# A change to a kernel

A Trainium2 kernel in Tile. Each change is traced through the code before it is run; then its result is given, and at the end why.

## The inputs

From the reference program:

~~~python
D_MODEL = 1024
BATCH = 1
SEQ = 1024
DEPTH = 1
CHUNK = 64
N_MEM = 256
HEAD_DIM = 64
D_MIX = D_MODEL
FOX_HEADS = D_MIX // 2 // HEAD_DIM
CHK_HEADS = D_MIX // 2 // HEAD_DIM
D_FOX = FOX_HEADS * HEAD_DIM
D_CHK = CHK_HEADS * HEAD_DIM
LEFT_CHUNKS = 8
BAND = (LEFT_CHUNKS + 1) * CHUNK
MAX_REL = 128
N_REL = 2 * MAX_REL + 1
Q_BLOCK = 128
MEM_HEADS = 4
MEM_HEAD_DIM = D_MODEL // MEM_HEADS
D_FF = 4 * D_MODEL
EPS = 1e-6
D_IN = 3 * D_FOX + FOX_HEADS + 3 * D_CHK
kernel_name = 'hybrid_fox_chunkrel_memxattn_block'
_drawn_inputs = setup_inputs
def setup_inputs(seed: int = 0) -> dict:
    key = jax.random.key(seed)
    ks = jax.random.split(key, 24)
    f32 = jnp.float32
    def w(k, shape, fan_in):
        return jax.random.normal(k, shape, f32) * fan_in ** -0.5
    def gain(k, n):
        return 1.0 + 0.05 * jax.random.normal(k, (DEPTH, n), f32)
    return {
        'x': jax.random.normal(ks[0], (BATCH, SEQ, D_MODEL), f32),
        'mem': jax.random.normal(ks[1], (BATCH, N_MEM, D_MODEL), f32),
        'w_in': w(ks[2], (DEPTH, D_MODEL, D_IN), D_MODEL),
        'b_fgt': 3.0 + 0.1 * jax.random.normal(ks[3], (DEPTH, FOX_HEADS), f32),
        'rel_bias': 0.2 * jax.random.normal(ks[4], (DEPTH, CHK_HEADS, N_REL), f32),
        'g_fox_out': gain(ks[5], D_FOX),
        'g_chk_out': gain(ks[6], D_CHK),
        'w_out': w(ks[7], (DEPTH, D_MIX, D_MODEL), D_MIX),
        'g_mix_pre': gain(ks[8], D_MODEL),
        'g_mix_post': gain(ks[9], D_MODEL),
        'g_mem_kv': gain(ks[10], D_MODEL),
        'w_mq': w(ks[11], (DEPTH, D_MODEL, D_MODEL), D_MODEL),
        'w_mk': w(ks[12], (DEPTH, D_MODEL, D_MODEL), D_MODEL),
        'w_mv': w(ks[13], (DEPTH, D_MODEL, D_MODEL), D_MODEL),
        'w_mo': w(ks[14], (DEPTH, D_MODEL, D_MODEL), D_MODEL),
        'g_mem_pre': gain(ks[15], D_MODEL),
        'g_mem_post': gain(ks[16], D_MODEL),
        'w_ff1': w(ks[17], (DEPTH, D_MODEL, D_FF), D_MODEL),
        'w_ff2': w(ks[18], (DEPTH, D_FF, D_MODEL), D_FF),
        'g_ff_pre': gain(ks[19], D_MODEL),
        'g_ff_post': gain(ks[20], D_MODEL),
    }
def setup_inputs(seed=0):
    import zlib
    import numpy as np
    out = dict(_drawn_inputs(seed))
    spreads = {}
    factors = {}
    for name, (base, spread) in spreads.items():
        noise = np.random.default_rng([zlib.crc32(name.encode()), seed]).standard_normal(out[name].shape)
        drawn = base * np.exp(spread * noise) if base else spread * noise
        out[name] = __import__('jax').numpy.asarray(drawn.astype(out[name].dtype))
    for name, factor in factors.items():
        out[name] = (out[name] * factor).astype(out[name].dtype)
    return out
~~~

## The kernel

This version passes the check below. Parts that the changes do not touch are left out, as marked.

~~~python
import math
from contextlib import ExitStack
import concourse.bass as bass
import concourse.tile as tile
from concourse import mybir
from concourse.masks import make_identity
F32 = mybir.dt.float32
F32R = mybir.dt.float32r
BF16 = mybir.dt.bfloat16
AF = mybir.ActivationFunctionType
ALU = mybir.AluOpType
PSUM = bass.MemoryType.PSUM
DRAM = bass.MemoryType.DRAM
P = 128
S = 1024
D = 1024
KC = D // P
# ... lines 18 to 23 left out
def f(ap):
    return ap.bitcast(F32)
# ... lines 26 to 43 left out
    def put(self, eng, at, cost, call, then=None, level=0):
        self.count += 1
        self.waiting[eng].append((level, at, self.count, cost, call, then))
    def load(self, at, call, then=None, took=4.5):
        self.put("D", at, 0.55, call, then and (lambda end: then(end + took)))
    def chain(self, at, parts, then=None, level=2):
# ... lines 50 to 52 left out
        more = lambda end: self.chain(end + (2.5 if eng == "D" else 0.05), parts[1:], then, level)
# ... lines 54 to 73 left out
    def run(self, streams, more=lambda: False):
# ... lines 75 to 99 left out
def build(ctx, tc, nc, out, t):
# ... lines 101 to 110 left out
    def mm_tile(shape, name, tag="mm"):
        return psp.tile(shape, F32, tag=tag, bufs=2, name=name)
    def u4(name, shape, dt=F32R):
        return up.tile(list(shape), dt, tag="u4", bufs=31, name=name)
    class Act:
        def __init__(self, name, n=HT):
            self.per = 1024 // n
            m = KC // self.per
            self.h = [u4(f"{name}_hi{i}", (P, self.per, n)) for i in range(m)]
            self.l = [u4(f"{name}_lo{i}", (P, self.per, n)) for i in range(m)]
        def hi(self, kc, cs=slice(None)):
            return self.h[kc // self.per][:, kc % self.per, cs]
        def lo(self, kc, cs=slice(None)):
            return self.l[kc // self.per][:, kc % self.per, cs]
    def mm3(ps, lh, ll, rh, rl, start, stop, more=False):
# ... lines 126 to 128 left out
    def rstd_of(ss, name):
        r = small.tile([P, 1], F32, tag="rstd", bufs=8, name=name)
        if ss.shape[1] > 1:
            nc.vector.tensor_reduce(r, ss, axis=mybir.AxisListType.X, op=ALU.add)
# ... lines 133 to 140 left out
    ident = const.tile([P, P], F32, name="ident")
    make_identity(nc, ident)
# ... lines 143 to 145 left out
    gcol = const.tile([P, KC], F32, name="gcol")
    gp = const.tile([P, KC], F32, name="gp")
    rall = const.tile([P, TB], F32, name="rall")
    od = [[dr.tile([3, P, HT], F32, name=f"od{k}_{h}") for h in range(2)] for k in range(KC)]
# ... lines 150 to 166 left out
    rows = []
    def bias_rows(part):
        if part == 0:
            rows.extend(p1.tile([8, 768], F32, tag="sp", bufs=5, name=k) for k in ("rrow", "rsrc"))
            nc.sync.dma_start(rows[1][:, 0:256], t["rel_rev"])
            return
        rrow, rsrc = rows
# ... lines 174 to 178 left out
    HALVES = [(slice(a * 64, a * 64 + 64), slice(64 - a * 64, 128 - a * 64)) for a in range(2)]
    flow = Flow()
    free = {k: Tokens(flow, n) for k, n in
            dict(s=2, tr=2, pv=2, mm=2, sp=5, p=2, klo=4, bias=2, raw=2, w=2, ot=3, qn=2, u4=7,
# ... lines 183 to 194 left out
    class Stock:
        def __init__(self):
            self.blocks = []
            for n, (kind, pr) in enumerate(ORDER):
# ... lines 199 to 201 left out
                self.blocks.append((("q", n), t["w_qk"][b], [P, KC, P]))
                if n > 3:
                    self.blocks.append((("v", n), t["w_v"][n - 4], [P, KC, P]))
                if n == 7:
                    self.blocks.append("mem")
                self.blocks.append((("k", n), t["w_qk"][b + 4], [P, KC, P]))
            self.blocks += [(("mk", nb), t["w_mk"][nb], [P, KC, P]) for nb in range(KC)]
# ... lines 209 to 213 left out
            mq = [[(("mq", th, h, nb), t["w_mq"][h * 2 + nb], [P, KC, P])
                   for h in range(4) for nb in range(2)] for th in range(2)]
            self.blocks += mq[0] + mq[1][:FIRST]
            self.blocks += [(("mo", 0, p, kp), src(kp), pair) for p, (_, src) in enumerate(MO) for kp in range(2)]
# ... lines 218 to 221 left out
            self.home.update({("mk", nb): "u4" for nb in range(1, KC, 2)})
# ... lines 223 to 241 left out
        def hi(self, key):
# ... lines 243 to 252 left out
        def lo(self, key, eng, half=None):
            raw, (hi, lo) = self.raw[key], self.w[key]
            if half is None:
                return eng.tensor_sub(lo, raw, f(hi))
            n = raw.shape[1] // 2
            c = slice(half * n, half * n + n)
            eng.tensor_sub(lo[:, c, :], raw[:, c, :], f(hi[:, c, :]))
        def split_now(self, n):
            for _ in range(n):
                key = self.to_split.pop(0)
                self.hi(key)
# ... lines 264 to 273 left out
        def pump(self):
# ... lines 275 to 290 left out
            while self.to_split and there(("raw", self.to_split[0])):
# ... lines 292 to 301 left out
                def halves(at, key=key, eng="V" if vec else "G"):
                    e = nc.vector if eng == "V" else nc.gpsimd
                    last = lambda end: (seen.__setitem__(key, end), free["u4" if self.spare.get(key) else "raw"].give(end))
                    if eng == "V":
                        flow.put(eng, at, 1.22, lambda: self.lo(key, e), last, 1)
                    else:
                        flow.put(eng, at, 1.3, lambda: self.lo(key, e, 0), lambda end: flow.put(
                            eng, end, 1.3, lambda: self.lo(key, e, 1), last, 2), 2)
                flow.put("S", flow.now, 1.06, lambda key=key: self.hi(key), halves, 2)
    def forget_gates():
# ... lines 312 to 329 left out
        def turn(g):
            tr = mm_tile([8, 4, P], f"ftr{g}", "tr")
            for j in range(4):
                nc.tensor.transpose(tr[:, j, :], e[:, g * 4 + j, :], ident)
# ... lines 334 to 379 left out
    def score_steps():
# ... lines 381 to 384 left out
        for n, a in heads:
            kind, pr = ORDER[n]
            h = pr * 2 + a
            for g in groups(n):
                probs[n, a, g] = {}
                for q in (1, 0) if kind == "f" else (0, 1):
# ... lines 391 to 399 left out
                    for j, (o, w) in enumerate(pieces):
# ... lines 401 to 410 left out
                        ps = mm_tile([P, HT], f"s{nm}{j}", "s")
# ... lines 412 to 448 left out
    def key_steps(n, g):
        kind = ORDER[n][0]
        lo = [block_range(kind, i) for i in (2 * g, 2 * g + 1)]
        kbs = list(range(lo[0], 2 * g + 2))
        out = []
        for c in range(0, len(kbs), 2):
            slots = [(j, q) for j in range(2) for q in range(2)]
            outside = lambda: [m for m, (j, q) in enumerate(slots) if not lo[q] <= kbs[c + j] <= 2 * g + q]
# ... lines 457 to 460 left out
    def turn_steps():
        for n, a, g in units:
            for c, (kbs, slots, dead) in enumerate(key_steps(n, g)):
# ... lines 464 to 468 left out
                live = slice(1 if dead == [0] else 0, 3 if dead == [3] else 4)
                whole = mark(("t", n, a, g, c))
                tr = mm_tile([P, 4, P], f"ptr{nm}", "tr")
                both = p1.tile([P, 2, 4, P], F32R, tag="ph", bufs=2, name=f"p{nm}")
                ph, pl = both[:, 0], both[:, 1]
                for m, (j, q) in enumerate(slots):
                    if m not in dead:
                        sp, b0, i = probs[n, a, g][q]
                        k = kbs[j] - b0
                        nc.tensor.transpose(tr[:, m, :], sp[:, k * P:(k + 1) * P], ident)
                def split(at, ph=ph, pl=pl, tr=tr, live=live, whole=whole):
                    def done(end):
                        whole(end)
# ... lines 482 to 489 left out
    def value_steps():
# ... lines 491 to 499 left out
        sums = {(kc, th): summed(kc, th) for kc in range(KC) for th in range(2)}
        for n, a, g in units:
# ... lines 502 to 505 left out
            for c, (kbs, slots, dead) in enumerate(steps):
                yield (0.35 if dead else 0.46, lambda: there(("t", n, a, g, c), ("v", n, 0), ("v", n, 1))
                       and (c or free["pv"].ready() and free["ot"].ready()))
                if c == 0:
                    free["pv"].take()
                    pv = mm_tile([P, 2, 2 * P], f"pv{n}{a}{g}", "pv")
                x = trs.pop((n, a, g, c))
                full = 1 if dead == [0] else 0
                for m, half in enumerate((full, 1 - full)):
# ... lines 515 to 555 left out
    def project_steps(what, n, part, ths=(0, 1)):
        kind, pr = ORDER[n]
        u = 3 if what == "v" else 2
        for th in ths:
            cs = slice(th * HT, (th + 1) * HT)
            for kc in range(KC):
                yield (0.681, lambda: kc or there((what, n)) and free["mm"].ready() and
                       (what == "v" or free["qn"].ready()) and (th or free["u4"].ready(u) and (what != "k" or free["klo"].ready(2))))
                if kc == 0:
                    free["mm"].take()
# ... lines 566 to 571 left out
                    ps = mm_tile([P, HT], f"{what}{n}_{th}")
                wh, wl = stock.w[what, n]
                mm3(ps, wh[:, kc, :], wl[:, kc, :], hT[th].hi(kc), hT[th].lo(kc), kc == 0, kc == KC - 1)
            if what == "v":
# ... lines 576 to 578 left out
                flow.put("V", flow.end, 0.7, lambda th=th, ps=ps, cs=cs: nc.vector.tensor_tensor(vt[n][:, cs], ps, rt[th], op=ALU.mult),
                         lambda at, th=th: (free["mm"].give(at), seen.__setitem__(("vt", n, th), at)), 1)
# ... lines 581 to 593 left out
            def halves(at, box=box, th=th, cs=cs):
                free["mm"].give(at)
                left = all_of(("qn", what, n, th), 2, free["qn"].give)
                for a, (own, oth) in enumerate(HALVES):
                    def hi(a=a, own=own):
                        if what == "q":
                            pv = box["x"].rearrange("p (a b) -> p a b", b=P)[:, :, ::1 if kind == "f" else -1]
                            dst = qs[n, a].rearrange("p (a b) -> p a b", b=P)[:, th * 4:th * 4 + 4, :]
                            nc.scalar.activation(dst[own], pv[own], AF.Copy, scale=-0.125)
                        else:
                            nc.scalar.activation(kd[n, a][own, cs], box["x"][own], AF.Copy)
                    def lo(a=a, own=own, oth=oth):
                        if what == "q":
                            pv = box["x"].rearrange("p (a b) -> p a b", b=P)[:, :, ::1 if kind == "f" else -1]
                            dst = qs[n, a].rearrange("p (a b) -> p a b", b=P)[:, th * 4:th * 4 + 4, :]
                            nc.vector.scalar_tensor_tensor(dst[oth], pv[own], -0.125, f(dst[own]), op0=ALU.mult, op1=ALU.subtract)
                        else:
                            nc.vector.tensor_sub(kl[n, a][own, cs], box["x"][own], f(kd[n, a][own, cs]))
                    copy = lambda x, own=own, oth=oth: nc.sync.dma_start(f(x[oth, cs]), f(x[own, cs]))
                    def then(at, a=a, lo=lo, copy=copy):
                        if what == "k":
                            flow.load(at, lambda: copy(kd[n, a]), part, 2.3)
                        flow.put("V", at, 0.63, lo, lambda end: (left(end), part(end) if what == "q" else flow.load(
                            end, lambda: copy(kl[n, a]), part, 2.3)), 1)
                    flow.put("S", at, 0.6, hi, then, 1)
            flow.put("V", flow.end, 0.7, scaled, halves, 1)
# ... lines 620 to 622 left out
    def side_steps():
# ... lines 624 to 634 left out
        for n in range(4, 8):
            for th in range(2):
                yield 0.436, lambda: there(("vt", n, th)) and free["tr"].ready()
                free["tr"].take()
                tr = mm_tile([P, 4, P], f"vtr{n}{th}", "tr")
                for b in range(4):
                    nc.tensor.transpose(tr[:, b, :], vt[n][:, th * HT + b * P:th * HT + (b + 1) * P], ident)
# ... lines 642 to 652 left out
        for k in range(0, KC, 2):
# ... lines 654 to 658 left out
            tr = mm_tile([P, 2, 2, P], f"tr_mem{k}", "tr")
            for j in range(2):
                for q in range(2):
                    nc.tensor.transpose(tr[:, j, q, :], mem_in[q][:, (k + j) * P:(k + j + 1) * P], ident)
# ... lines 663 to 698 left out
    def memory_key_steps(keep):
        for nb in range(KC):
            for kc in range(0, KC, 2):
                yield 0.72, lambda: there(("mT", kc)) and (kc or there(("mk", nb)) and free["mm"].ready()
# ... lines 703 to 709 left out
                if kc == 0:
                    free["mm"].take()
                    ps = mm_tile([P, NM], f"mk{nb}")
                for j in range(kc, kc + 2):
                    mm3(ps, wh[:, j, :], wl[:, j, :], mT.hi(j), mT.lo(j), j == 0, j == KC - 1)
            stock.done(("mk", nb))
            flow.put("S", flow.end, 0.4, lambda nb=nb, ps=ps: nc.scalar.activation(km.hi(nb), ps, AF.Copy),
                     lambda at, nb=nb, ps=ps: flow.put("V", at, 0.43, lambda: nc.vector.tensor_sub(
                         km.lo(nb), ps, f(km.hi(nb))), free["mm"].give, 1), 1)
        keep.append(km)
    def memory_value_steps(keep):
        mT = mem_in[2]
        vh, vl = [], []
        for nh, bank in enumerate(("s", "tr")):
            cs = slice(nh * HT, (nh + 1) * HT)
            ps = []
            for kp in range(4):
                for m in range(2):
                    yield 1.362, lambda: there(("mv", nh, kp)) and (kp or m or free[bank].ready(2)) \
# ... lines 729 to 735 left out
                    if kp == 0:
                        free[bank].take()
                        ps.append(mm_tile([P, HT], f"mv{nh}{m}", bank))
                    wh, wl = stock.w["mv", nh, kp]
                    ms = slice(m * P, (m + 1) * P)
                    for j in range(2):
                        kc = kp * 2 + j
                        mm3(ps[m], mT.hi(kc, ms), mT.lo(kc, ms), wh[:, j, :], wl[:, j, :], kc == 0, kc == KC - 1)
                    if kp == 3:
                        flow.put("S", flow.end, 0.6, lambda m=m, p=ps[m], cs=cs: nc.scalar.activation(vh[m][:, cs], p, AF.Copy),
                                 lambda at, m=m, p=ps[m], cs=cs, bank=bank: flow.put("V", at, 0.7, lambda: nc.vector.tensor_sub(
                                     vl[m][:, cs], p, f(vh[m][:, cs])), free[bank].give, 1), 1)
# ... lines 748 to 753 left out
    class WeightSums:
        def __init__(self):
            self.left = [0, 1]
        def pump(self):
# ... lines 758 to 776 left out
            for i, (n, (a, b)) in enumerate((("12", (0, 1)), ("11", (0, 0)), ("22", (1, 1)), ("21", (1, 0)))):
# ... lines 778 to 826 left out
    def rstd_steps(g, ths=(0, 1)):
        for th in ths:
# ... lines 829 to 832 left out
            ps = mm_tile([P, 4, P], f"ssh{th}{g}", "pv")
            for b in range(4):
                nc.tensor.transpose(ps[:, b, :], sq[:, b * P:(b + 1) * P], ident)
            free["u4"].give(flow.end)
            def add(rs=rs, ps=ps):
                nc.vector.tensor_reduce(rs, ps, axis=mybir.AxisListType.X, op=ALU.add)
# ... lines 839 to 914 left out
    def mix_steps(g):
        for th, nh in ((0, 0), (0, 1), (1, 0), (1, 1)):
            cs = slice(nh * HT, (nh + 1) * HT)
            for b in range(4):
                c = slice(b * P, (b + 1) * P)
                for k in range(4):
                    yield (0.681, lambda: k % 2 or there(("wo", g, nh, k // 2)) and (k or
                           there(("y", th, g)) and free["mm"].ready()
                           and (free["klo"].ready() if g == 0 else there(("yb", th)))))
                    if k == 0:
                        free["mm"].take()
                        if g == 0:
                            free["klo"].take()
                        ps = mm_tile([P, HT], f"yw{th}{g}{nh}{b}")
# ... lines 929 to 932 left out
                if g == 0:
                    yt = y_half(f"yt{th}{nh}{b}")
                    def leave(at, yt=yt, ps=ps, th=th, b=b, cs=cs):
                        flow.put("S", at, 0.63, lambda: nc.scalar.activation(
                            f(yt), ps, AF.Copy, scale=parts["rs", th, 0][:, b:b + 1]), lambda at: (
                                free["mm"].give(at), flow.load(at, lambda: nc.sync.dma_start(yd[th * 4 + b][:, cs], f(yt)),
                                                               lambda end: (free["klo"].give(end), stored[th](end)), 2.3)))
                    when(("rs", th, 0), flow.end, leave)
                else:
# ... lines 942 to 945 left out
                    def rest(at, yc=yc, ssc=ssc, cs=cs, n=th * 4 + b, nh=nh):
                        free["mm"].give(at)
# ... lines 948 to 964 left out
    def row_steps(nm, th, dst, name):
        for a in (0, 2):
            for k in range(0, KC, 2):
# ... lines 968 to 976 left out
                tr = mm_tile([P, 2, 2, P], f"tr_{name}{th}{a}{k}", bk)
                for j in range(2):
                    for q in range(2):
                        nc.tensor.transpose(tr[:, j, q, :], y[a + q][:, (k + j) * P:(k + j + 1) * P], ident)
# ... lines 981 to 991 left out
    def query_steps(th, first=0, last=8):
        for h in range(4):
            for nb in range(2):
                for kc in range(KC if first <= h * 2 + nb < last else 0):
                    yield (0.681, lambda: (kc or there(("mq", th, h, nb)) and free["mm"].ready() and free["q"].ready())
                           and there(*(("h2", "T", th, a, kc // 2 * 2) for a in (0, 2))))
                    if kc == 0:
                        free["mm"].take()
                        free["q"].take()
                        ps = mm_tile([P, HT], f"mq{th}{h}{nb}")
                    wh, wl = stock.w["mq", th, h, nb]
                    act = acts["h2", th]
                    mm3(ps, wh[:, kc, :], wl[:, kc, :], act.hi(kc), act.lo(kc), kc == 0, kc == KC - 1)
# ... lines 1005 to 1010 left out
                flow.put("S", flow.end, 0.6, lambda a=a, ps=ps: nc.scalar.activation(a, ps, AF.Copy, scale=0.0625),
                         lambda at, a=a, b=b, ps=ps, key=("qm", th, h, nb): flow.put(
                             "V", at, 0.7, lambda: nc.vector.scalar_tensor_tensor(
                                 b, ps, 0.0625, f(a), op0=ALU.mult, op1=ALU.subtract),
                             lambda end: (free["mm"].give(end), seen.__setitem__(key, end))))
        for _ in range(8 if last == 8 else 0):
            free["u4"].give(flow.end)
    def memory_score_steps():
        for th in range(2):
            for h in range(4):
                for b in range(4):
# ... lines 1022 to 1025 left out
                    bs = slice(b * P, (b + 1) * P)
                    ps = mm_tile([P, NM], f"ms{th}{h}{b}", "s")
                    for nb in range(2):
                        qh, ql = qm[th, h, nb]
                        mm3(ps, qh[:, bs], ql[:, bs], km.hi(h * 2 + nb), km.lo(h * 2 + nb), nb == 0, nb == 1)
                    st = small.tile([P, 3], F32, tag="mst", bufs=4, name=f"mst{th}{h}{b}")
                    pr = pm[th, h, b] = p2x.tile([P, NM], F32, tag="mp", bufs=4, name=f"mp{th}{h}{b}")
                    top = lambda st=st, ps=ps: nc.vector.tensor_reduce(
                        st[:, 0:1], ps, axis=mybir.AxisListType.X, op=ALU.max, negate=True)
# ... lines 1035 to 1044 left out
    def memory_turn_steps():
        for th in range(2):
            for h in range(4):
                for b2 in range(2):
# ... lines 1049 to 1054 left out
                    tr = mm_tile([P, 2, 2, P], f"mtr{th}{h}{b2}", "tr")
                    for j in range(2):
                        for m in range(2):
                            nc.tensor.transpose(tr[:, m, j, :], pm[th, h, b2 * 2 + j][:, m * P:(m + 1) * P], ident)
# ... lines 1059 to 1064 left out
    of, quarters = {}, {}
    whole = {(n, k): all_of(("A", n, k), 2) for n in ("A11", "A12", "A22", "S1", "S2", "S3", "S4") for k in range(2)}
    def split_quarter(n, kb, src, at):
        h, l = (x[:, kb, :] for x in quarters[n])
        flow.chain(at, [("S", 0.36, lambda: nc.scalar.activation(h, src, AF.Copy)),
                        ("V", 0.42, lambda: nc.vector.tensor_sub(l, src, f(h)))], whole[n, kb // 2], 0)
    def memory_sum_steps():
        q = slice(0, 256), slice(256, 512)
        def splits(names, k, at, then=None):
            for n in names:
                i, c = {"S1": (2, 1), "S2": (0, 0), "S3": (0, 1), "S4": (2, 0)}[n]
                src = of[i + k][:, :, q[c]]
                h, l = (x[:, 2 * k:2 * k + 2, :] for x in quarters[n])
                def done(end, n=n):
                    whole[n, k](end)
                    whole[n, k](end)
# ... lines 1081 to 1084 left out
        def tiles(*names):
            for n in names:
                for _ in range(2):
                    free["u4"].take()
                quarters[n] = u4(f"{n}h", (P, 4, 256)), u4(f"{n}l", (P, 4, 256))
        for k in range(2):
# ... lines 1091 to 1094 left out
            V = lambda out, x, y, op: lambda: op(out, x, y)
# ... lines 1096 to 1108 left out
    def product_quarters():
        X, Y = {}, {}
        for p, (a, _) in enumerate(MO):
            on = Y if p in (1, 3, 5) else X
            tag, fresh = "mm" if on is Y else "s", p in (0, 1, 3)
            for kp in range(2):
                for tp in range(2):
# ... lines 1116 to 1122 left out
                    if kp == tp == 0 and fresh:
                        for i in range(2):
                            on[i] = mm_tile([P, HT], f"ym0{p}{i}", tag)
                    wh, wl = stock.w["mo", 0, p, kp]
                    ah, al = quarters[a]
                    c = slice(tp * P, tp * P + P)
# ... lines 1129 to 1137 left out
    def leave(p, tp, ps, tag):
        b, nh = ((tp, 0), (tp, 0), (tp, 1), (2 + tp, 1), (2 + tp, 1), (tp, 1), (2 + tp, 0))[p]
        y, ss = (x[b] for x in ys["m", 0])
        cs = slice(nh * HT, (nh + 1) * HT)
# ... lines 1142 to 1161 left out
    def memory_out_steps():
        for th in range(2):
            for h in range(4):
                done = all_of(("o", th, h), 2) if th else None
                for nb in range(2):
# ... lines 1167 to 1169 left out
                    if nb == 0:
# ... lines 1171 to 1174 left out
                        else:
                            of[h] = u4(f"of{h}", (P, 2, HT), F32)
                            for n in {0: ("A11",), 2: ("A12", "A22")}.get(h, ()):
                                quarters[n] = u4(f"{n}h", (P, 4, 256)), u4(f"{n}l", (P, 4, 256))
                    free["pv"].take()
                    ps = mm_tile([P, HT], f"mo{th}{h}{nb}", "pv")
# ... lines 1181 to 1200 left out
    def product_steps(th, nhs):
        for nh in nhs:
            cs = slice(nh * HT, (nh + 1) * HT)
            ps = {}
            first = [(kp, b) for bs in ((0, 1), (2, 3)) for kp in range(2) for b in bs]
            for kp, b in first + [(kp, b) for kp in (2, 3) for b in range(4)]:
                tag = "mm" if b < 2 else "s"
                yield (1.362, lambda: there(("mo", th, nh, kp), ("o", th, kp)) and (kp or free[tag].ready()
                       and (("m", th) in ys or free["u4"].ready(4))))
                if kp == 0:
# ... lines 1211 to 1213 left out
                    ps[b] = mm_tile([P, HT], f"ym{th}{nh}{b}", tag)
                wh, wl = stock.w["mo", th, nh, kp]
                c = slice(b * P, (b + 1) * P)
# ... lines 1217 to 1247 left out
    def filler_steps(keep):
        for n in range(8):
            part = all_of(("qk", n), 12)
            for ths in ((0,), (1,)) if n == 0 else ((0, 1),):
                yield from project_steps("q", n, part, ths)
                if n > 3:
                    yield from project_steps("v", n, part)
                yield from project_steps("k", n, part, ths)
# ... lines 1256 to 1274 left out
    with tc.manual_schedule():
# ... lines 1276 to 1278 left out
        warm = mm_tile([P, P], "warm", "tr")
# ... lines 1280 to 1284 left out
        def load_first(kc):
# ... lines 1286 to 1292 left out
            for c in (slice(0, HT), slice(HT, HT + NV)) if kc == 0 else (slice(0, HT + NV),):
# ... lines 1294 to 1303 left out
        xrow = []
        def load_row(b):
            if b % 4 == 3:
                r = u4(f"x_{b}", (P, D), F32)
            else:
                r = p1.tile([P, D], F32, tag="bias" if b % 4 else "sp", bufs=2 if b % 4 else 5, name=f"x_{b}")
            nc.sync.dma_start(r, t["x"][b * P:(b + 1) * P, :])
            xrow.append(r)
        for kc in range(KC):
            load_first(kc)
            if kc == 0:
                load_wv1(0, 0, 1)
        load_wv1(0, 1, 4)
        load_wv1(1)
        for b in range(4):
            load_row(b)
        for kp in range(4):
            load_xt(kp)
        vs = [[u4(f"vs{g}_{i}", (P, 2, 4, P)) for i in range(4)] for g in range(2)]
        def wv_split(hi, lo, raw, eng, first=False):
            if first:
                nc.vector.tensor_copy(hi, raw)
            else:
                nc.scalar.activation(hi, raw, AF.Copy)
            return lambda: eng.tensor_sub(lo, raw, f(hi))
        w0, w1 = [], []
        hT = [Act(f"hT{h}") for h in range(2)]
        def plain_split(th, kc, lows=None):
            x, g = xf[th][kc][:, 0:HT], gp[:, kc:kc + 1]
            h, l = hT[th].hi(kc), hT[th].lo(kc)
            nc.scalar.activation(h, x, AF.Copy, scale=g)
            if lows is None:
                nc.vector.scalar_tensor_tensor(l, x, g, f(h), op0=ALU.mult, op1=ALU.subtract)
            else:
                lows.append(lambda: nc.vector.scalar_tensor_tensor(l, x, g, f(h), op0=ALU.mult, op1=ALU.subtract))
        ssx = [small.tile([P, 4], F32, tag="ss4", bufs=2, name=f"ss4{th}") for th in range(2)]
        def square(b):
            junk = p1.tile([P, D], BF16, tag="ph", bufs=2, name=f"junk{b}")
            nc.scalar.activation(junk, xrow[b], AF.Square, scale=1.0 / 32.0, accum_out=ssx[b // 4][:, b % 4:b % 4 + 1])
        rt = []
        def root(th):
            r = rall[:, th * 4:th * 4 + 4]
            nc.gpsimd.tensor_scalar(r, ssx[th], EPS, None, op0=ALU.add)
            nc.gpsimd.tensor_tensor(r, r, mhalf[:, 0:4], op=ALU.pow)
            d = p1.tile([P, 2, 4, P], F32R, tag="ph", bufs=2, name=f"diag{th}")
            for b in range(4):
                nc.vector.tensor_scalar(d[:, 0, b, :], ident, r[:, b:b + 1], 1.0, op0=ALU.mult, op1=ALU.mult)
            for b in range(4):
                nc.vector.scalar_tensor_tensor(d[:, 1, b, :], ident, r[:, b:b + 1], f(d[:, 0, b, :]),
                                               op0=ALU.mult, op1=ALU.subtract)
            return d
        def spread(th, d, tag):
            ps = mm_tile([P, HT], f"rt{th}", tag)
            for m in range(2):
                nc.tensor.matmul(ps, ones_r, d[:, m].rearrange("p a b -> p (a b)"), start=m == 0, stop=m == 1)
            r = p1.tile([P, HT], F32, tag="rt", bufs=2, name=f"rt{th}")
            nc.scalar.activation(r, ps, AF.Copy)
            rt.append(r)
        def value_banks(g, th):
            tags = (("mm", "s"), ("tr", "pv"))[g]
            n = 264 if g == 0 else 256
            return [mm_tile([P, n], f"v{g}{th}{b}", tags[b // 2]) for b in range(4)]
        def value_rounds(banks, kc, ws):
            hs, ls = ([x(kc, slice(b * P, (b + 1) * P)) for b in range(4)] for x in (hT[0].hi, hT[0].lo))
            for m, (xs, w) in enumerate(((hs, ws[kc][0]), (ls, ws[kc][0]), (hs, ws[kc][1]))):
                for b in range(4):
                    nc.tensor.matmul(banks[b], xs[b], w, start=kc == 0 and m == 0, stop=kc == KC - 1 and m == 2)
        def value_part(banks, th, w, kcs):
            for kc in kcs:
                for b in range(4):
                    c = slice(b * P, (b + 1) * P)
                    mm3(banks[b], hT[th].hi(kc, c), hT[th].lo(kc, c), *w[kc], kc == 0, kc == KC - 1)
        def values_out(g, th, banks):
            for b in range(4):
                kb = th * 4 + b
                r = rall[:, kb:kb + 1]
                src = banks[b][:, 0:256].rearrange("p (h d) -> p h d", d=64)
                dh = vs[g][kb // 2][:, kb % 2, :, 0:64]
                nc.scalar.activation(dh, src, AF.Copy, scale=r)
                if g == 0:
# ... lines 1384 to 1389 stand in the diff
                pair = [u4(f"{m}v0{kc}", (P, 2, NV)) for m in ("whi", "wlo")]
            lows = []
            plain_split(0, kc, lows)
            w0.append(tuple(m[:, kc % 2, :] for m in pair))
            low = wv_split(*w0[kc], xf[0][kc][:, HT:], nc.vector, kc == 1)
            lows.pop(0)()
            low()
            value_rounds(V, kc, w0)
            if kc == 0:
                W = value_banks(1, 0)
                w = [[wp.tile([P, 4, 256], F32R, tag=m, bufs=2, name=f"{m}v1{i}") for m in ("whi", "wlo")]
                     for i in range(2)]
                w1.extend((h[:, j, :], l[:, j, :]) for h, l in w for j in range(4))
                wv_split(*w1[0], vraw[0][:, 0, :], nc.vector, True)()
                value_rounds(W, 0, w1)
        for i in range(2):
            h, l = w[i]
            wv_split(h[:, 1 - i:, :], l[:, 1 - i:, :], vraw[i][:, 1 - i:, :], nc.gpsimd)()
        for b in range(4):
            square(b)
        for b in range(4, 8):
            load_row(b)
        nc.sync.dma_start(bfgt, t["b_fgt"].to_broadcast([P, 8]))
        nc.sync.dma_start(gcol, t["g_heads"])
        stock.load(3)
        value_part(W, 0, w1, range(1, KC))
        d = root(0)
        values_out(0, 0, V)
        for kc in range(4):
            plain_split(1, kc)
        spread(0, d, "s")
        V = value_banks(0, 1)
        value_part(V, 1, w0, range(4))
        for kc in range(4, 8):
            plain_split(1, kc)
        value_part(V, 1, w0, range(4, 5))
        for b in range(4, 8):
            square(b)
        values_out(1, 0, W)
        d = root(1)
# ... lines 1430 to 1442 stand in the diff
        km, vmh, vml = attention_phase()
    p1s.close()
    p2s = ExitStack()
    p2 = pool("p2", stack=p2s)
    p2xs = ExitStack()
    p2x = pool("p2x", stack=p2xs)
    with tc.manual_schedule():
        free["wq"].give(flow.now)
        gains["mix"] = gain(p2, t["g_mix_post"], "g_mix_post")
        flow.pumps[1] = Rows().pump
        flow.run([memory_out_steps(), memory_turn_steps(), memory_score_steps(), memory_sum_steps(), rstd_steps(1, (1,)), second_rows(),
                  second_filler()], lambda: stock.to_load or stock.to_split)
    p2xs.close()
    gmpost, gffpre = gains["memo"], gains["ff"]
    o = [outs[1, h] for h in range(4)]
    y, ss = ys["m", 1]
    h3 = [acts["h3", 0]]
    NP = FF // (2 * P)
    AHEAD = 7
    gd = [[dr.tile([P, 2, HT], F32, name=f"gd{i}_{k}") for k in range(NP // 2)] for i in range(7)]
    p1d = [dr.tile([P, 2, HT], F32, name=f"p1d{j}") for j in range(AHEAD)]
    prs = ExitStack()
    pr = pool("pr", stack=prs, side="right")
    region = [True]
    def t2(name):
        if region[0]:
            return pr.tile([P, HT], F32, tag="t2", bufs=9, name=name)
        return pf.tile([P, HT], F32, tag="t2", bufs=11, name=name)
    banks = [0]
    def bank(name, tag=None):
        if tag is None:
            tag = ("mm", "s", "tr", "pv")[banks[0] % 4]
            banks[0] += 1
        return mm_tile([P, HT], name, tag)
    class Block:
        def __init__(self, name, tiles=None):
            self.h, self.l = tiles or ([u4(f"{name}_hi{i}", (P, 2, HT)) for i in range(2)],
                                       [u4(f"{name}_lo{i}", (P, 2, HT)) for i in range(2)])
        def at(self, kc):
            return self.h[kc // 2][:, kc % 2, :], self.l[kc // 2][:, kc % 2, :]
    B11 = Block("B11", (h3[0].h[0:2], h3[0].l[0:2]))
    B21 = Block("B21", (h3[0].h[2:4], h3[0].l[2:4]))
    def raw_w(src, name):
        raw = wp.tile([P, D], F32, tag="wraw", bufs=3, name=name)
        nc.sync.dma_start(raw, src)
        return raw
    class HiLo:
        def __init__(self, raw, n, p, tag, bufs, name):
            self.raw = raw
            self.hi = p.tile([P, n], F32R, tag=f"{tag}hi", bufs=bufs, name=f"{tag}hi_{name}")
            self.lo = p.tile([P, n], F32R, tag=f"{tag}lo", bufs=bufs, name=f"{tag}lo_{name}")
        def split_hi(self):
            nc.scalar.activation(self.hi, self.raw, AF.Copy)
        def split_lo(self, eng):
            eng.tensor_sub(self.lo, self.raw, f(self.hi))
        def both(self, eng):
            self.split_hi()
            self.split_lo(eng)
            return self
    def product(ps, w, off, blk, more=False):
        for kc in range(4):
            c = slice(off + kc * P, off + (kc + 1) * P)
            xh, xl = blk.at(kc)
            mm3(ps, w.hi[:, c], w.lo[:, c], xh, xl, kc == 0 and not more, kc == 3, more)
    def ff1_raw(fb):
        return raw_w(t["w_ff1"][fb].rearrange("p a b -> p (a b)"), f"wf{fb}")
    def relu2(c):
        nc.scalar.activation(c, c, AF.Relu)
        nc.scalar.activation(c, c, AF.Square)
    def put(j, i, c):
        nc.sync.dma_start(gd[i][j // 2][:, j % 2, :], c)
    def first_row(j, wa, tags=(None, None)):
        x = bank(f"px{j}", tags[0])
        product(x, wa, 0, B11)
        yb = bank(f"py{j}", tags[1])
        product(yb, wa, HT, B21)
        p1 = t2(f"p1_{j}")
        nc.scalar.activation(p1, x, AF.Copy)
        g11 = t2(f"g11_{j}")
        return x, p1, g11, lambda: nc.vector.tensor_add(g11, yb, p1)
    was = {}
    def split_ahead(j, raw, apart=False):
        if apart:
            h = HiLo.__new__(HiLo)
            h.raw, h.hi, h.lo = raw, u4(f"wah{j}", (P, D)), u4(f"wal{j}", (P, D))
# ... lines 1528 to 1530 left out
    def ahead(j):
        _, p1, g11, add = first_row(j, was.pop(j), ("mm", "s"))
# ... lines 1533 to 1539 left out
    for i in range(4):
        for a in range(2):
            xf[i, a] = pr.tile([P, HT], F32, tag="xf", bufs=8, name=f"xf{i}{a}")
            s = (slice(None), slice(None), slice(a * 256, a * 256 + 256))
# ... lines 1544 to 1549 left out
    class Turn:
        def __init__(self, a, i):
            self.a, self.i = a, i
        def turn(self):
            a, self.src = self.a, []
            for kp in (self.i, self.i + 2):
                tr = mm_tile([P, 2, 2, P], f"trx{a}{kp}", ("tr", "pv")[self.i])
                for j in range(2):
                    for q in range(2):
                        k = kp * 2 + j
                        nc.tensor.transpose(tr[:, j, q, :], y[2 * a + q][:, k * P:(k + 1) * P], ident)
                self.src.append(tr.rearrange("p j q b -> p (j q b)"))
        def hi(self, n, s):
# ... lines 1563 to 1565 left out
            c = slice(a * 256, a * 256 + 256)
# ... lines 1567 to 1570 left out
        def sums(self):
# ... lines 1572 to 1577 left out
            lo22 = self.hi("B22", b22)
            nc.vector.tensor_sub(d2, b22, d1)
            lo2 = self.hi("T2", d2)
            nc.vector.tensor_sub(c12, b22, c12)
            lo1 = self.hi("T1", d1)
            lo22()
            nc.vector.tensor_sub(d4, d2, d4)
            lo3 = self.hi("T3", c12)
            lo4 = self.hi("T4", d4)
# ... lines 1587 to 1611 left out
    for b in range(4):
        c = slice(b * P, (b + 1) * P)
        ps = mm_tile([P, HT], f"ym11{b}", "tr" if b < 2 else "pv")
# ... lines 1615 to 1650 left out
    k0, k1 = slice(0, HT), slice(HT, D)
# ... lines 1652 to 1662 left out
        def sums(self, eng=nc.gpsimd):
# ... lines 1664 to 1694 left out
        both = u4(f"p1r{j}", (P, 2, HT), F32)
# ... lines 1696 to 1738 left out
    def prepare(s):
# ... lines 1740 to 1744 left out
        else:
            ah, al = [wp.tile([P, D], F32R, tag=m, bufs=2, name=f"{m}f{s}") for m in ("whi", "wlo")]
            bh, bl = [pws[s % 3].tile([P, D], F32R, tag=f"v{s % 3}{m}", bufs=1, name=f"v{m}f{s}")
                          for m in ("hi", "lo")]
# ... lines 1749 to 1769 left out
    with manual:
        sums = lambda: None
        for j in range(NP):
# ... lines 1773 to 1782 left out
            if j < AHEAD:
                p1, g11 = saved.pop(j)
                x = bank(f"px{j}")
# ... lines 1786 to 1799 left out
            z = bank(f"pz{j}")
# ... lines 1801 to 1820 left out
            v = bank(f"pv{j}")
# ... lines 1822 to 1850 left out
        def squares(b, nh, bank=None):
            y = yc[b][:, nh * HT:(nh + 1) * HT] if bank is None else bank
# ... lines 1853 to 1856 left out
            g = yg[b, nh] = u4(f"yg{b}{nh}", (P, HT), F32) if bank is not None else y
# ... lines 1858 to 1867 left out
        def finish(b):
            for nh in range(2):
                cs = slice(nh * HT, (nh + 1) * HT)
# ... lines 1871 to 1873 left out
        def four(name, tags):
            return [mm_tile([P, HT], f"{name}{tp}", tags[tp // 2]) for tp in range(4)]
        def multiply(banks, tps, ss, more):
            for s in ss:
                ah, al, bh, bl = ops[s]
                k = steps[s][1]
                for j in range(2):
                    cs = slice(j * HT, (j + 1) * HT)
                    for tp in tps:
                        c = slice(j * HT + tp * P, j * HT + (tp + 1) * P)
                        mm3(banks[tp], ah[:, c], al[:, c], bh[:, cs], bl[:, cs],
# ... lines 1885 to 1889 left out
        def gather(n, tp, ps):
            lo, hi = tp, tp + 4
# ... lines 1892 to 1897 left out
            elif n == 3:
                nc.scalar.activation(half(hi, 1), ps, AF.Copy)
            elif n == 4:
                nc.vector.tensor_add(half(hi, 1), ps, half(hi, 1))
# ... lines 1902 to 1904 left out
        def finished(n):
            for tp in range(4):
                lo, hi = tp, tp + 4
                if n == 1:
                    later.append(lambda b=lo: squares(b, 0))
                elif n == 4:
                    later.append(lambda b=hi: squares(b, 1))
# ... lines 1912 to 1917 left out
        X = Y = None
        for n in range(7):
            if n == 0:
                X = four(f"fx{n}", ("mm", "s"))
            elif n in (1, 3):
                Y = four(f"fy{n}", ("tr", "pv"))
            banks = Y if n in (1, 3, 5) else X
            tail = 3 if n == 6 else 0
            for k in range(NK - tail):
# ... lines 1927 to 1939 left out
                multiply(banks, range(4), [s], n in (2, 4, 5, 6))
# ... lines 1941 to 1946 left out
            if n < 6:
                for tp in range(4):
                    gather(n, tp, banks[tp])
                finished(n)
        for tp in range(4):
            multiply(X, [tp], range(len(steps) - 3, len(steps)), True)
            if tp:
                finish(tp + 3)
            squares(tp + 4, 0, X[tp])
            inverse(tp + 4)
        finish(7)
def _layout(i):
# ... lines 1959 to 1962 left out
    def blocks(w):
        return a(w.reshape(KC, P, -1, P).transpose(2, 1, 0, 3))
    def rows(w):
        return a(w.reshape(KC, P, -1).transpose(1, 0, 2))
# ... lines 1967 to 1972 left out
    return {
# ... lines 1974 to 1977 left out
        "x_wv0": a(np.concatenate([i["x"][0][:HT].T, fv[:, :256], fg], 1).reshape(KC, P, -1)),
        "w_v1": rows(fv[:, 256:]),
# ... lines 1980 to 1982 left out
        "g_heads": a(np.concatenate([i["g_fox_out"][0], i["g_chk_out"][0]]).reshape(KC, P).T),
# ... lines 1984 to 1990 left out
        "g_pre": a(i["g_mix_pre"][0].reshape(KC, P).T),
# ... lines 1992 to 2005 left out
~~~

## The check

Each version is built for the chip and then run in the instruction-level simulator with its race detector on. The run must end, and the outputs must be finite and agree with the reference within bounds. A version can fail by a data race, a semaphore race, a deadlock, NaN or inf, wrong values, a read of memory that it has not written, or a refusal by the build. The simulator fills memory that was never written with NaN and refuses most reads of bytes that still belong to an earlier tile. Tile gives a tile its slot at its first write; tiles of one tag take their slots in the order in which the code first writes them, while other ready work may be reordered; a deadlock over slots is found when the kernel is built.

## Change 1, to the kernel above

~~~diff
--- before.py
+++ after.py
@@ -1384,6 +1384,31 @@
                     nc.scalar.activation(fcol[:, kb, :], banks[b][:, 256:264], AF.Copy, scale=r)
                 nc.vector.scalar_tensor_tensor(vs[g][kb // 2][:, kb % 2, :, 64:128], src, r, f(dh),
                                                op0=ALU.mult, op1=ALU.subtract)
+        ROWS = slice(0, 64), slice(64, 128)
+        def value_rows(banks, th, w):
+            for b in (0, 2):
+                for part in range(2):
+                    for kc in range(KC):
+                        for m in range(3):
+                            for r, rows in enumerate(ROWS):
+                                n = b + (r ^ part)
+                                c = slice(n * P, (n + 1) * P)
+                                x = (hT[th].hi, hT[th].lo, hT[th].hi)[m](kc, c)
+                                nc.tensor.matmul(banks[n], x[rows], w[kc][m == 2][rows],
+                                                 start=kc == 0 and m == 0 and part == 0,
+                                                 stop=kc == KC - 1 and m == 2 and part == 1)
+        def turns_by_rows():
+            X = mm_tile([P, 8, 64], "pbx", "mm")
+            Y = mm_tile([P, 8, 64], "pby", "mm")
+            Z = mm_tile([P, 4, P], "pbz", "s")
+            x = f(hT[0].h[0])[:, 0, :]
+            for i in range(8):
+                nc.tensor.transpose(Z[:, i % 4, :], x[:, i % 4 * P:i % 4 * P + P], ident)
+            for i in range(16):
+                for bank, rows in zip((X, Y), ROWS):
+                    nc.tensor.transpose(bank[:, i % 8, :], x[rows, i % 4 * P:i % 4 * P + P], ident[rows, rows])
+            for i in range(8):
+                nc.tensor.transpose(Z[:, i % 4, :], x[:, i % 4 * P:i % 4 * P + P], ident)
         V = value_banks(0, 0)
         for kc in range(KC):
             if kc % 2 == 0:
@@ -1430,13 +1455,14 @@
         value_part(V, 1, w0, range(5, 8))
         spread(1, d, "pv")
         W = value_banks(1, 1)
-        value_part(W, 1, w1, range(KC))
+        value_rows(W, 1, w1)
         gparts, gate_turn, gate_scan, gate_store = forget_gates()
         stock.split_now(2)
         values_out(0, 1, V)
         for call in gparts:
             call()
         values_out(1, 1, W)
+        turns_by_rows()
         bias_rows(0)
         flow.put("V", 8.0, 2.0, lambda: bias_rows(1), lambda at: flow.load(at, lambda: nc.sync.dma_start(rd, rows[0])), 3)
         flow.free.update(V=3.0, S=3.0)
~~~

### Trace

1. The diff, in order.
 - Hunk 1 adds `ROWS`, two partition slices of 64.
 - Hunk 1 adds `value_rows(banks, th, w)`: matmuls with 64 contraction rows into the four `value_banks` tiles.
 - Hunk 1 adds `turns_by_rows()`: PSUM tiles `pbx` and `pby` (tag "mm") and `pbz` (tag "s"), written by transposes of `hT[0].h[0]`.
 - Hunk 2 replaces `value_part(W, 1, w1, range(KC))` by `value_rows(W, 1, w1)`.
 - Hunk 2 calls `turns_by_rows()` after `values_out(1, 1, W)`.

2. Operands of `value_rows`. `hT[th].hi(kc, c)` is `[128,128]` in F32R, and `x[rows]` is `[64,128]`, starting at partition 0 or 64. `w[kc][m == 2]` picks index 0 (high) for m=0,1 and index 1 (low) for m=2; `[rows]` gives `[64,256]` at the same start partition. `value_banks(1, 1)` has n=256, so each output is `[128,256]` fp32, 1 KiB in one bank. Both operands start at 0 or at 64, legal row positions by the Trainium skill's TensorE page. Dtypes match those in `value_part`.

3. Does the sum still match? Take b=0. For part=0, r=0 gives n=0 and r=1 gives n=1, so bank 0 takes rows 0-63 and bank 1 takes rows 64-127. For part=1, r=0 gives n=1 and r=1 gives n=0, so each bank takes its other half. Over kc 0..7 and m 0..2, a bank receives 24 matmuls per half and 48 in all, covering 128 rows of hi·hi, lo·hi and hi·lo. The b=2 trip does the same for banks 2 and 3. `c` follows n, so the token block matches its bank. The arithmetic is the same as before, apart from summation order.

4. Flags: `start` needs kc=0, m=0, part=0. Each bank gets exactly one such matmul, its first. In part 1 no start is given, so it adds onto part 0. `stop` falls on kc=7, m=2, part=1, each bank's last. Every output covers all 128 partitions and the same 256 columns, so the has-written bits agree. Accumulation closes.

5. Slots for W: `value_banks(1, 1)` uses tags "tr" and "pv", two buffers each. The preceding `spread(1, d, "pv")` writes one "pv" tile, which is read by `nc.scalar.activation(r, ps, AF.Copy)`, and the earlier W was read in `values_out(1, 0, W)`. First writes go in the order banks 0, 1, 2, 3, as before. Each slot has a reader already issued to release it, so no wait cycle arises.

6. Who writes a bank, from which row tile? Within part 0 of b=0 the order is: row tile 0 to bank 0, row tile 64 to bank 1, repeated 24 times. Two neighbours on the array always hold different banks, so those may run together. Within part 1 it is row tile 0 to bank 1, row tile 64 to bank 0, again disjoint.

7. What happens at the turn from part 0 to part 1? The last part-0 pair is kc=7, m=2: r=0 into bank 0, then r=1 (partitions 64-127) into bank 1. The very next instruction is part=1, kc=0, m=0, r=0: partitions 0-63 into bank 1, `banks[0 + (0 ^ 1)]`. So two consecutive matmuls from different row tiles write one bank, the same 128 partitions and the same 256 columns. After it, r=1 goes into bank 0, which row tile 0 wrote two instructions before the turn's first write.

8. Does anything order those two? Both are on the TensorE queue. Tile gives queue order for two TensorE instructions, which suffices except across row tiles; here both write one PSUM tile. The Trainium skill on PSUM states that different row tiles cannot access one bank at the same time and that software has to synchronise them; such pairs raise a collision at four or more fp32 columns. Here it is 256 columns.

9. Could timing save it? The row-tile-0 matmul into bank 1 needs its row group free, and that group's previous matmul into bank 0 was issued just before the row-64 one. The skill's TensorE page gives starts of concurrent row tiles about 4 ns apart and completion in program order. Row tile 0 therefore becomes free slightly before row tile 64 has drained into bank 1. In-order completion does not stop two streams from writing in the same cycles. No instruction waits between them, and loading of weights to the idle row group can be pulled ahead, so nothing printed closes the overlap.

10. The same turn recurs for b=2: row tile 64 into bank 3, then row tile 0 into bank 3. The passage from b=0 to b=2 is clean: its last writes go to banks 1 and 0, and the next go to banks 2 and 3.

11. `turns_by_rows`: `hT[0].h[0]` is `[P, 2, 512]`, so `[:, 0, :]` is `[128,512]`, and columns `i % 4 * P` run 0..511. `Z` is `[128,4,128]`, 2 KiB. `X` and `Y` are `[128,8,64]`, 2 KiB each. A row transpose takes `[64,128]` with `ident[rows, rows]`, 64×64, into `[128,64]`; the shapes agree, all in F32. The source was written by `plain_split(0, 0, lows)`, and `ident` by `make_identity`.

12. Collisions there: `zip((X, Y), ROWS)` gives X only rows 0-63 and Y only rows 64-127 on all 16 trips, so each row tile has its own bank. Z is written only by full-height transposes, in a third bank. Rewritten columns of X, such as i=0 and i=8, come from the same row tile. The "mm" and "s" slots were last held by V of `value_banks(0, 1)`, read by `values_out(0, 1, V)` already issued. X, Y and Z have no reader, so their release depends only on the transposes themselves, and no output uses them.

13. Weighing: operands, sums, flags and slots close, and the added transposes keep row tiles to separate banks. What stands is the turn of `part`, where row tile 64 and row tile 0 follow one another into the same W bank with only queue order, twice in the kernel. Should the streams happen not to overlap, the values would be right; the printed code supplies no order that ensures it. The expected first failure is a PSUM bank conflict between two TensorE writes.

Verdict before the run: it fails with a data race (chance of passing: 24 in 100).

### Result

The version failed with a data race.

~~~text
PsumBankConflict: PSUM bank conflict (core 0): PE WRITE(v111_672) and the earlier PE WRITE(v111_672) both use PSUM bank 0, partitions 0-31, and nothing orders them: the earlier instruction is PE instruction #348 and engine PE is only synchronized with PE instructions through #202. PSUM collision: two Tensor Engine matmuls from different row tiles (stationary operands at SBUF partitions 64 and 0, tiling mode 64x128) write the same PSUM bank quadrant (partitions 0-127 and 0-127) without ordering. The PE array runs different row tiles of one tiling mode concurrently; on trn2 this is NRT error 1004 (PSUM_COLLISION) at 4 or more fp32 columns per matmul and silently wrong sums at 1-2 columns.
Prior Instruction I-722 :  PE Matmult out=[dt.float32@v111_672_set:[[256, 128], [1, 256]]] in=[dt.float32r@wlov11_250_set+66304:[[1024, 64], [1, 256]], dt.float32r@hT1_hi3_214_set+66176:[[1024, 64], [1, 128]]] start_tensor_calc=False stop_tensor_calc=False tile_size=(64, 128) tile_position=(64, 0) 
Current Instruction I-723 :  PE Matmult out=[dt.float32@v111_672_set:[[256, 128], [1, 256]]] in=[dt.float32r@whiv10_247_set:[[1024, 64], [1, 256]], dt.float32r@hT1_hi0_211_set+128:[[1024, 64], [1, 128]]] start_tensor_calc=False stop_tensor_calc=False tile_size=(64, 128) tile_position=(0, 0) 
~~~

## Trying a fix

Steps 7, 8 and 10 found this fault. I-722 is the last matmul of `part` 0, from partition 64; I-723 is the first of `part` 1, from partition 0. Both write `v111_672`, with synchronization only through #202. The `b` = 2 trip repeats it.

~~~diff
--- before.py
+++ after.py
@@ -1389,4 +1389,10 @@
             for b in (0, 2):
                 for part in range(2):
+                    if part:
+                        gate = mm_tile([P, P], f"vgate{b}", "s")
+                        seen_gate = small.tile([P, 1], F32, tag="rstd", bufs=8, name=f"vgr{b}")
+                        nc.tensor.transpose(gate, ident, ident)
+                        nc.vector.tensor_copy(seen_gate, gate[:, 0:1])
+                        nc.tensor.transpose(gate, ident, ident)
                     for kc in range(KC):
                         for m in range(3):
@@ -1455,9 +1461,9 @@
         value_part(V, 1, w0, range(5, 8))
         spread(1, d, "pv")
+        values_out(0, 1, V)
         W = value_banks(1, 1)
         value_rows(W, 1, w1)
         gparts, gate_turn, gate_scan, gate_store = forget_gates()
         stock.split_now(2)
-        values_out(0, 1, V)
         for call in gparts:
             call()
~~~

The second transpose into `gate` must wait for VectorE's read of the first, which completes after all of `part` 0, so both swapped banks are ordered. Moving `values_out(0, 1, V)` forward releases the "s" banks; without that, the gate would wait for a later reader. Risks are the changed order of first writes in `u4` and a further refusal hidden in `turns_by_rows`, whose row tiles do keep separate banks. Closure looks likelier than either. Chance of passing: 77 in 100.

The patched version passed the check.

The patch cures the fault: the second transpose into `gate` waits for VectorE's read of the first, so both swapped banks are ordered. The new lines also cover the turn at `b` = 2. They give up overlap of the row tiles at each turn and take an "s" bank, for which `values_out(0, 1, V)` moved forward; no run tested that move alone. The patched version was not run on a chip.

## Why change 1 failed

The rule is the Trainium skill's PSUM page: different row tiles may not write one bank at the same time, and software must order them; Tile leaves two TensorE writes to queue order. Before the change, `value_part` multiplied over all 128 partitions, a single row tile, so queue order was enough. The hazard exists on the chip as well: the page measured error 1004 at four or more fp32 columns. This exact pair was not run there.

The trace in hindsight. Steps 7 and 8 decided it: the one named the turn between the two parts, the other the missing order. The counts of step 3 hold: 8·3 = 24 matmuls per half and 48 per bank.

The result settles the doubt of step 9 for the check: between row tiles of one tiling mode that write one PSUM bank quadrant, the checker accepts neither queue order nor in-order completion as ordering. Step 10's second turn was not reached by the message; the patched version orders it with the same lines. Step 12's clearance of the 64-row transposes is borne out by the patched version, which still has `zip((X, Y), ROWS)` with one bank per row tile.

Step 3's comparison with `value_part` leans on the left-out body of `mm3`, and step 12's last holders of the "mm" and "s" slots lean on left-out lines of `forget_gates`; the deciding steps rest on printed lines.

To carry over. When matmuls or transposes are split over row tiles, list which row tile writes each PSUM bank in issue order, above all where an outer loop swaps the assignment. Two TensorE writes from different row tiles of one tiling mode into one PSUM bank quadrant need explicit ordering, whether or not they are neighbours in the queue; queue order does not provide it.
